# A change to a kernel

A Trainium2 kernel in raw Bass. Each change is traced through the code before it is run; then its result is given, and at the end why.

## The inputs

From the reference program:

~~~python
D_MODEL = 1024
BATCH = 1
SEQ = 256
DEPTH = 1
PLE_DIM = 256
SGU_CHUNK = 128
SGU_GROUPS = 8
SGU_WIDTH = D_MODEL
SGU_GROUP_DIM = SGU_WIDTH // SGU_GROUPS
ATT_HEADS = 16
HEAD_DIM = 64
ATT_WIDTH = ATT_HEADS * HEAD_DIM
MOBA_BLOCK = 256
MOBA_TOPK = 3
Q_CHUNK = 64
REL_BUCKETS = 32
REL_MAX_DIST = 1024
D_FF = 4 * D_MODEL
EPS = 1e-6
SPLITS = (SGU_WIDTH, SGU_WIDTH, ATT_WIDTH, ATT_WIDTH, ATT_WIDTH, D_MODEL, D_MODEL)
IN_COLS = sum(SPLITS)
_gather_blocks = jax.vmap(jax.vmap(lambda blocks, idx: blocks[idx]))
SSD_HEAD_DIM = 64
D_SSD = D_MODEL
SSD_HEADS = D_SSD // SSD_HEAD_DIM
SSD_GROUPS = 2
SSD_STATE = 128
CONV_K = 4
SSD_CHUNK = 128
CONV_CH = D_SSD + 2 * SSD_GROUPS * SSD_STATE
ATTN_HEAD_DIM = 64
D_ATTN = D_MODEL
ATTN_Q_HEADS = D_ATTN // ATTN_HEAD_DIM
ATTN_KV_HEADS = 2
Q_PER_KV = ATTN_Q_HEADS // ATTN_KV_HEADS
D_KV = ATTN_KV_HEADS * ATTN_HEAD_DIM
WINDOW = 128
ATTN_SCALE = ATTN_HEAD_DIM ** -0.5
D_MIX = D_SSD + D_ATTN
MOE_GROUPS = 8
TOP_K = 2
def setup_inputs(seed=0):
    out = dict(first_inputs(seed))
    for name, value in second_inputs(seed + 1).items():
        if name != "x":
            out[name + "_2"] = value
    return out
def setup_inputs(seed=0):
    import zlib
    import numpy as np
    out = dict(_drawn_inputs(seed))
    spreads = {}
    factors = {'ln_v_g': 3.988,
     'ln_v_b': 6.666,
     'norm_ple_g': 5.083,
     'conv_b_2': 2.727,
     'd_skip_2': 6.491,
     'ssd_norm_2': 3.778,
     'attn_sinks_2': 5.111,
     'attn_norm_2': 2.793,
     'norm_ffn_2': 4.178,
     'norm_final_2': 2.818}
    for name, (base, spread) in spreads.items():
        noise = np.random.default_rng([zlib.crc32(name.encode()), seed]).standard_normal(out[name].shape)
        drawn = base * np.exp(spread * noise) if base else spread * noise
        out[name] = __import__('jax').numpy.asarray(drawn.astype(out[name].dtype))
    for name, factor in factors.items():
        out[name] = (out[name] * factor).astype(out[name].dtype)
    return out
~~~

## The kernel

This version passes the check below. Parts that the changes do not touch are left out, as marked.

~~~python
from contextlib import ExitStack
import math
import numpy as np
import concourse.bass as bass
from concourse import mybir
F32 = mybir.dt.float32
F32R = mybir.dt.float32r
I32 = mybir.dt.int32
ALU = mybir.AluOpType
ACT = mybir.ActivationFunctionType
AX_X = mybir.AxisListType.X
P = 128
D = 1024
S = 256
MT = S // P
KT = D // P
HEADS, DH = 16, 64
# ... lines 18 to 24 left out
TAPS = 4
NE, EG = 64, 8
# ... lines 27 to 35 left out
Q_SCALE = DH ** -0.5
PANELS = ([("v", 0), ("v", 1), ("u", 0), ("u", 1), ("q", 0), ("q", 1), ("k", 0), ("k", 1),
# ... lines 38 to 42 left out
NP = len(PANELS)
AT = {panel: p for p, panel in enumerate(PANELS)}
# ... lines 45 to 60 left out
def program(nc, x_in, p_in, norm_mix_g, w_in, w_sgu, b_sgu, ln_v_g, ln_v_b, rel_bias, w_out, norm_ffn_g,
# ... lines 62 to 68 left out
    def panel_source(kind, j):
# ... lines 70 to 78 left out
        if kind in ("ff2", "wo2"):
            w, rows, half = {"ff2": w_ff2, "wo2": w_out_2}[kind], D * (j // 2), 512 * (j % 2)
# ... lines 81 to 87 left out
    with ExitStack() as ctx:
# ... lines 89 to 99 left out
        raw, w_split, h_both, _, heT, pick_r, pick_g, put, gates_seen, slots, hT = in_turn(
# ... lines 101 to 105 left out
        hid_hi, hid_lo, _, merged_lo, t_hi, t_lo, xeT, _, minus_ident, scales, h_e, y_lo, y_hi, areas = in_turn(
# ... lines 107 to 115 left out
        ident = sb("ident", [P, P])
# ... lines 117 to 124 left out
        stats = sb("stats", [P, 16])
# ... lines 126 to 135 left out
        def area(n, k=1):
            return areas[:, n:n + k, :].rearrange("p a n -> p (a n)")
        def rows_area(n):
            return area(n).rearrange("p (m c) -> p m c", m=MT)
        def cols_area(n, tiles=KT):
# ... lines 141 to 155 left out
        p_rows = area(8)[:, 1024:1536].rearrange("p (m c) -> p m c", m=MT)
        pT_hi, pT_lo = hid_hi[:, 0:2, :], hid_lo[:, 0:2, :]
        p_proj = rows_area(9)
        gate_rows = rows_area(5)
        q2T, xraw, xc, sz = (cols_area(0), area(1, 2)[:, 0:CT * (S + TAPS - 1)].rearrange("p (c t) -> p c t", c=CT),
                             area(3, 2)[:, 0:CT * S].rearrange("p (c t) -> p c t", c=CT), rows_area(5))
        scale_row = area(6)[:, 0:S]
        xtok, xdt, y, att = rows_area(6), rows_area(7), rows_area(8), rows_area(9)
        k2T = area(4)[:, 1024:1280]
# ... lines 165 to 170 stand in the diff
        cbm = sb("cbm_all", [P, 512])[:, :].rearrange("p (m g l) -> p m g l", m=MT, g=2)
        dts = dts_all[:, :].rearrange("p (n m h) -> p n m h", n=16, m=MT)
        t_all = rows_area(1)
        gains = rows_area(5)
        routerw = area(4)[:, 512:512 + KT * (EG + NE)].rearrange("p (k n) -> p k n", k=KT)
        pick = pick_r[:, :, :, :].bitcast(F32)
        diagonals = scales[:, 0:MT * P].rearrange("p (m c) -> p m c", m=MT)
        gate_of_slot = stats[:, 12:13]
        logits = area(3)[:, 0:144].rearrange("p (m e) -> p m e", m=MT)
# ... lines 180 to 193 left out
        banks = [four_banks[b // 4][:, b % 4, :] for b in range(8)]
# ... lines 195 to 200 left out
        w_rounded, w_ready = sem("w_rounded"), sem("w_ready")
# ... lines 202 to 207 left out
        squares, mean_ready, root_ready, rstd_ready = sem("squares"), sem("mean_ready"), sem("root_ready"), sem("rstd_ready")
        xn_a, xn_d, turned, hT_a, hT_d = sem("xn_by_scalar"), sem("xn_by_vector"), sem("turned"), sem("hT_by_scalar"), sem("hT_by_vector")
# ... lines 210 to 215 left out
        merged, x_ready, hid_squared, hid_rounded, hid_ready = (sem("merged"), sem("x_ready"), sem("hid_squared"),
# ... lines 217 to 221 left out
        x_turned, xtok_a, xtok_d, xdt_ready = sem("x_turned"), sem("xtok_by_scalar"), sem("xtok_by_vector"), sem("xdt_ready")
# ... lines 223 to 230 left out
        sums_stored, sums_spread, skipped = sem("sums_stored"), [sem(f"sums_spread_{m}") for m in range(MT)], sem("skipped")
        diag_made, diag_taken, xde_ready, state_made, state_ready, off_made = (sem("diag_made"), sem("diag_taken"), sem("xde_ready"),
                                                                               sem("state_made"), sem("state_ready"), sem("off_made"))
        y_gated = sem("y_gated")
        t_made, t_rounded, t_ready, routed, route_max, route_exp, marks_ready, ranks_made, marks_done = (
            sem("t_made"), sem("t_rounded"), sem("t_ready"), sem("routed"), sem("route_max"), sem("route_exp"), sem("marks_ready"), sem("ranks_made"), sem("marks_done"))
        pair_landed = {(w, half): sem(f"{w}_{half}_landed") for w in ("gate", "odd_gate", "up", "down")
# ... lines 238 to 242 left out
        left_made, half_projected, half_added = sem("left_made"), sem("half_projected"), sem("half_added")
# ... lines 244 to 249 left out
        downed, ye_a, ye_d, scattered = sem("downed"), sem("ye_by_scalar"), sem("ye_by_vector"), sem("scattered")
# ... lines 251 to 254 left out
        last_landed = {w: sem(f"last_quarter_of_{w}_landed") for w in ("up", "down")}
        def col(name, k):
            return cols[:, ROWS[name][0] + k:ROWS[name][0] + k + 1]
        def linker(eng, step):
            count = [0]
            def link(ins):
                count[0] += 1
                ins.then_inc(step, 1)
                eng.wait_ge(step, count[0])
# ... lines 264 to 290 left out
        def parts(p):
            k, n = shape(p)
            n += HEADS if PANELS[p][0] == "kv2" else 0
            return [w_split[:, 1 - p % 2, i, 0:k * n].rearrange("p (k n) -> p k n", k=k) for i in range(2)]
        def expert_panel(w, e, odd):
            s = {"up": 0, "down": 2, "gate": 4}[w] + e
            place = area(6 + 2 * e, 2) if w == "gate" and not odd else slots[:, s, :]
            return place.rearrange("p (k n) -> p k n", k=4 if w == "down" else 8)
        TURNS = [(xn, "norm_mix_g"), (None, None), (x, "norm_ffn_g"), (x, "norm_ple_g"),
                 (x, "norm_mix_2"), (att, "attn_norm"), (y, "ssd_norm"), (x, "norm_ffn_2")]
        T_MIX, T_MERGED, T_FFN, T_PLE, T_MIX2, T_ATT, T_SSD, T_FFN2 = range(8)
        def turns_before(t):
            return 4 * (t - (t > T_MERGED))
# ... lines 304 to 309 stand in the diff
        def turn_bank(t, b):
            if t in (T_FFN, T_MIX2):
                return banks[pair_of(AT["wo" if t == T_FFN else "pg", b // 2]) + b % 2]
            if t == T_PLE:
                return banks[2 - pair_of(AT["pg", 0]) + b % 2]
            if t == T_MIX:
                return banks[(5, 6, 7, 4)[b]]
            if t == T_ATT:
# ... lines 318 to 344 left out
        def _(sp):
            sp.dma_start(x[:, :, :], x_in[0].rearrange("(m p) c -> p m c", p=P)).then_inc(x_loaded, 16)
            for q in range(2 * NP):
                p, (kind, j) = q // 2, PANELS[q // 2]
                k = shape(p)[0] // 2
                if q >= RAW:
                    sp.wait_ge(w_ready, q - RAW + 1)
                rows, source = slice(k * (q % 2), k * (q % 2) + k), panel_source(kind, j)
                if kind == "q2":
                    for group in range(2):
                        sp.dma_start(loaded(q)[:, :, S * group:S * group + S], source[group][:, rows, :]).then_inc(landed[q % RAW], 16)
                elif loads(q) == 2:
                    for e in range(2):
                        sp.dma_start(loaded(q)[DH * e:DH * e + DH], source[e][:, rows, :]).then_inc(landed[q % RAW], 16)
                else:
                    sp.dma_start(loaded(q), source[:, rows, :]).then_inc(landed[q % RAW], 16)
                if q == 0:
                    load_rows(sp, ("norm_mix_2", "conv_w", "conv_b", "ssd_norm", "attn_norm", "norm_ffn_2"))
                if q == 1:
                    sp.dma_start(table[0:BUCKETS, :], rel_bias).then_inc(table_loaded, 16)
                    sp.dma_start(area(6)[0:BUCKETS + 1, 0:LINE], bucket_of_line).then_inc(table_loaded, 16)
                    sp.dma_start(w_s, w_sgu[0].rearrange("g t s -> t g s")).then_inc(ws_loaded, 16)
                if q == 3:
                    sp.dma_start(ln_vecs[:, 0, :], ln_v_g.to_broadcast([P, D])).then_inc(ln_loaded, 16)
                    sp.dma_start(ln_vecs[:, 1, :], ln_v_b.to_broadcast([P, D])).then_inc(ln_loaded, 16)
                    sp.dma_start(b_row.rearrange("p g t -> p (g t)"),
                                 b_sgu.rearrange("a g t -> a (g t)").to_broadcast([P, D])).then_inc(ln_loaded, 16)
                if q == 11:
                    for n, v in enumerate((dt_bias, a_log, d_skip, attn_sinks)):
                        sp.dma_start(heads4[:, n, :], v.to_broadcast([P, HEADS])).then_inc(heads_loaded, 16)
                    sp.dma_start(dtw[:, :, :], columns(w_in_2, 2560, HEADS)).then_inc(dtw_loaded, 16)
            def load(w, i, pair, odd, beyond, closing=False):
                weights, used = {"gate": (w_gate, gated), "up": (w_up, upped), "down": (w_down, downed)}[w]
                tokens = [None if beyond is None else tokens_of(pair, e) for e in range(2)]
# ... lines 379 to 404 stand in the diff
                def next_load(w, i):
                    load(w, first + i, i, i % 2, beyond)
                with sp.Fori(0, EARLY // 2) as j:
                    for n in (0, 1):
                        for w, ahead in (("gate", 2), ("up", 1), ("down", 1)):
                            load(w, 2 * j + n + ahead + first, 2 * j + n + ahead, (n + ahead) % 2, beyond)
                for i in (EARLY + 1, EARLY + 2):
                    next_load("up", i)
                    next_load("gate", i + 1)
                    next_load("down", i)
                next_load("up", EARLY + 3)
                next_load("down", EARLY + 3)
                for i in range(EARLY + 4, PAIRS - 1):
                    next_load("gate", i)
                    next_load("up", i)
                    next_load("down", i)
# ... lines 421 to 429 stand in the diff
            with sp.If(fullest > SLOTS):
                with sp.Fori(1, PASSES) as r:
                    for w in ("gate", "up", "down"):
                        load(w, r * PAIRS, 0, 0, r * SLOTS)
                    load("gate", r * PAIRS + 1, 1, 1, r * SLOTS)
                    rest_of_pass(r * PAIRS, r * SLOTS)
            for m in range(MT):
                sp.wait_ge(out_ready, m + 1)
                sp.dma_start(out[0, P * m:P * m + P, 512:], xn[:, m, 512:]).then_inc(out_stored, 16)
                if m == 0:
                    sp.wait_ge(out_by_scalar, 1)
                    sp.dma_start(out[0, 0:P, 0:512], xn[:, 0, 0:512]).then_inc(out_stored, 16)
            sp.wait_ge(out_stored, 32 * MT)
        @block.gpsimd
        def _(pool):
# ... lines 445 to 472 left out
            for half in range(2):
                at = slice(512 * half, 512 * half + 512)
                pool.wait_ge(x_ready, X_MLP + 2 * half + 2)
# ... lines 476 to 479 left out
            pool.wait_ge(turned, turns_before(T_MIX2) + 4)
            pool.wait_ge(rstd_ready, 5)
            for m in range(MT):
                nc.gpsimd.tensor_scalar(x[:, m, :], xg[:, m, :], stats[:, 8 + m:9 + m], 1.0, ALU.mult, ALU.mult).then_inc(x_ready, 1)
# ... lines 484 to 510 left out
            for m in range(MT):
                nc.gpsimd.tensor_tensor(y[:, m, :].rearrange("p (h d) -> p h d", h=HEADS), xtok[:, m, :].rearrange("p (h d) -> p h d", h=HEADS),
                                        heads4[:, 2, :].unsqueeze(2).to_broadcast([P, HEADS, DH]), ALU.mult).then_inc(skipped, 1)
            pool.wait_ge(y_gated, MT + 1)
            pool.dma_start(gains[:, 0, :], norm_ffn_2.to_broadcast([P, D])).then_inc(gains_loaded, 16)
            pool.dma_start(gains[:, 1, :], norm_final.rearrange("(a n) -> a n", a=1).to_broadcast([P, D])).then_inc(gains_loaded, 16)
            pool.dma_start(routerw[:, :, 0:EG], columns(w_router_group, 0, EG)).then_inc(router_loaded, 16)
            pool.dma_start(routerw[:, :, EG:], columns(w_router_expert, 0, NE)).then_inc(router_loaded, 16)
            nc.gpsimd.tensor_copy(above_b, above[:, :]).then_inc(flags_made, 1)
            nc.gpsimd.tensor_copy(ones_b, ones[:, :]).then_inc(flags_made, 1)
# ... lines 521 to 528 stand in the diff
                    nc.gpsimd.tensor_tensor(to, row, gain, ALU.mult).then_inc(t_made, 1)
        @block.scalar
        def _(act):
            link = linker(act, act_step)
            act_ = nc.scalar.activation
            def sum_squares(src, n, squared, first=0):
                for i in range(D // n):
                    part = slice(n * i, n * i + n)
                    last = act_(squared[:, 0, part], src[:, 0, part], ACT.Square,
                                accum_out=stats[:, first + i:first + i + 1])
# ... lines 539 to 542 left out
            def norm(t, n_stats):
                norms[0] += 1
                act.wait_ge(mean_ready, norms[0])
                act_(stats[:, 4:4 + n_stats], stats[:, 4:4 + n_stats], ACT.Sqrt).then_inc(root_ready, 1)
            def norm_x(ready, count, squared):
                load_roots()
                act.wait_ge(ready, count)
# ... lines 550 to 552 left out
            def turn(t, places=range(4)):
                _, gain = TURNS[t]
                for b in places:
                    act.wait_ge(turned, turns_before(t) + b + 1)
                    for k in (2 * b, 2 * b + 1):
                        psum = turn_bank(t, b)[:, S * (k % 2):S * (k % 2) + S]
                        last = act_((hT if t == T_FFN2 else h_hi)[:, k, :], psum, ACT.Copy, scale=col(gain, k) if gain else 1.0)
                    last.then_inc(hT_a, 1)
# ... lines 561 to 572 left out
            def empty(kind, j):
                p = AT[kind, j]
                act.wait_ge(panel_done, p + 1)
                for b, engine in enumerate(EMPTIED_BY[kind]):
# ... lines 577 to 580 left out
                    tiles = slice(4 * j + 2 * b, 4 * j + 2 * b + 2)
                    if kind == "v":
                        ins = act_(v_rows[:, b, half], bank[:, :], ACT.Gelu_apprx_tanh)
                    elif kind in ("ga", "gb"):
                        dst = {"ga": sgaT, "gb": sgbT}[kind][:, tiles, :]
                        ins = act_(dst.rearrange("p k t -> p (k t)"), bank[:, :], ACT.Tanh, scale=0.5)
                    elif kind == "pg":
                        ins = act_(gate_rows[:, b, half], bank[:, :], ACT.Sigmoid, scale=stats[:, 8 + b:9 + b])
                    elif kind == "z":
                        ins = act_(sz[:, b, half], bank[:, :], ACT.Silu if j else ACT.Copy, scale=mix_scale[:, b:b + 1])
                    elif kind == "q2":
                        ins = act_(q2T[:, 4 * j + 2 * b:4 * j + 2 * b + 2, :].rearrange("p k t -> p (k t)"), bank[:, :], ACT.Copy,
                                   scale=Q_SCALE)
                    elif kind == "va":
                        ins = act_(va[:, b, half], bank[:, :], ACT.Copy)
                    elif kind == "kv2":
                        act.wait_ge(row_ready, 1)
                        for m in range(MT):
                            at = (P + HEADS) * m
                            act_(dts[:, 15, m], bank[:, at + P:at + P + HEADS], ACT.Copy, scale=mix_scale[:, m:m + 1])
                            ins = act_(v2[:, m, :], bank[:, at:at + P], ACT.Copy, scale=mix_scale[:, m:m + 1])
                    elif kind == "xbc":
                        ins = act_(xraw[:, 4 * j + 2 * b:4 * j + 2 * b + 2, TAPS - 1:],
                                   bank[:, :].rearrange("p (c t) -> p c t", c=2), ACT.Copy)
                    ins.then_inc(emptied_a, 1)
# ... lines 606 to 626 left out
            def head_exp(n):
# ... lines 628 to 630 left out
                act_(soft[:, b, late], soft[:, b, late], ACT.Exp, bias=peak[:, n % 4, 0:1], scale=sign,
                     accum_out=head_sum[:, n % 4, 0:1])
                last = act_(soft[:, b, early], soft[:, b, early], ACT.Exp, bias=peak[:, n % 4, 1:2], scale=sign,
                            accum_out=head_sum[:, n % 4, 1:2])
# ... lines 635 to 666 left out
            for b in range(4):
# ... lines 668 to 670 left out
                source, hi, _ = halves_of_rows(q, b % 2)
# ... lines 672 to 754 left out
            act.wait_ge(x_ready, X_PLE)
# ... lines 756 to 760 left out
            act.wait_ge(mean_ready, norms[0])
# ... lines 762 to 767 left out
            act_(dts[:, 2], dts[:, 1], ACT.Exp, scale=-1.0).then_inc(dt_exp, 1)
# ... lines 769 to 801 left out
            for b in (1, 3):
                act.wait_ge(x_turned, b + 1)
                act_(xtok[:, b // 2, 512:1024], x_turn_bank(b)[:, :], ACT.Copy).then_inc(xtok_a, 1)
# ... lines 805 to 813 left out
            act.wait_ge(w_rounded, 2 * AT["wo2", 3] + 1)
            split(2 * AT["wo2", 3] + 1)
            act.wait_ge(heads_kept, 2 * HEADS)
            for half in range(2):
                last = act_(softT_flat[:, 0:512], att[:, 0, 512 * half:512 * half + 512], ACT.Square,
                            accum_out=stats[:, 2 * half:2 * half + 1])
# ... lines 820 to 824 left out
            for g in range(SSD_G):
                last = act_(state[:, 512 * g:512 * g + 512], banks[FIRST + g][:, :], ACT.Copy)
            last.then_inc(state_ready, 1)
            load_roots()
            norms[0] += 1
            act.wait_ge(mean_ready, norms[0])
            act_(stats[:, 4:6], stats[:, 4:6], ACT.Sqrt).then_inc(root_ready, 1)
            act.wait_ge(rstd_ready, norms[0])
# ... lines 833 to 839 stand in the diff
            turn(T_SSD, (2, 3))
            split(2 * AT["wo2", 1])
# ... lines 842 to 853 stand in the diff
            for m in range(MT):
                last = act_(diagonals[:, m, :], ident[:, :], ACT.Copy, scale=stats[:, 8 + m:9 + m])
            last.then_inc(t_rounded, 1)
            for m in range(MT):
                act.wait_ge(t_made, 3 + m)
                act_(t_hi[:, m, :], t_all[:, m, :], ACT.Copy, scale=stats[:, 8 + m:9 + m]).then_inc(t_rounded, 1)
            for n in range(2 * MT):
                act.wait_ge(left_made, n + 1)
                act_(t_lo[:, n // 2, 512 * (n % 2):512 * (n % 2) + 512], banks[LEFT[n]][:, :], ACT.Copy).then_inc(t_ready, 1)
# ... lines 863 to 865 left out
            def gather(couple, half, bank=0):
                act.wait_ge(gathered, 4 * couple + 2 * half + 1)
                act_(xeT[:, 4 * half:4 * half + 2].rearrange("p k o s -> p (k o s)"), banks[bank][:, :], ACT.Copy).then_inc(xe_a, 1)
            def experts(couple, odd, first=False, last=False):
# ... lines 870 to 878 left out
                act_(heT[:, :, :].rearrange("p c s -> p (c s)"), banks[2][:, :], ACT.Copy).then_inc(heT_ready, 1)
                act.wait_ge(put_turned, i + 1)
                if not first:
                    act.wait_ge(ye_d, i)
                act_(gates_seen[:, :], banks[3][:, 0:S], ACT.Copy, accum_out=gate_of_slot).then_inc(gate_kept, 1)
# ... lines 884 to 886 left out
                for half in range(2):
# ... lines 888 to 892 left out
                    act_(to, banks[half][:, :], ACT.Copy, scale=gate_of_slot).then_inc(ye_a, 1)
# ... lines 894 to 904 left out
            with act.If(fullest > SLOTS):
# ... lines 906 to 914 left out
                act.wait_ge(scattered, PAIRS * PASSES)
# ... lines 916 to 921 left out
            act.wait_ge(scattered, PAIRS)
            act_(area(6)[:, 1024:1536], banks[7][:, :], ACT.Square, accum_out=stats[:, 3:4]).then_inc(squares, 1)
            norm(None, MT)
            act.wait_ge(rstd_ready, norms[0])
            for m in range(MT):
                act.wait_ge(half_gained, m + 1)
                act_(xn[:, m, 0:512], xn[:, m, 0:512], ACT.Copy, scale=stats[:, 8 + m:9 + m]).then_inc(out_by_scalar, 1)
# ... lines 929 to 931 left out
        def _(pe):
            mm, turn_tile = nc.tensor.matmul, nc.tensor.transpose
# ... lines 934 to 937 left out
            def turn(t, places=range(4)):
                src, _ = TURNS[t]
                for b in places:
                    for k in (2 * b, 2 * b + 1):
                        for m in range(MT):
                            at = S * (k % 2) + P * m
                            last = turn_tile(turn_bank(t, b)[:, at:at + P], src[:, m, P * k:P * k + P], ident[:, :])
                    last.then_inc(turned, 1)
            def hT_ready(t, k=KT - 1):
                pe.wait_ge(hT_d, 4 * t + k // 2 + 1)
            def product(psum, a, a_at, b, b_at, start, stop, shared=False):
                for n, (i, j) in enumerate(((0, 0), (0, 1), (1, 0))):
                    last = mm(psum, a[i][a_at], b[j][b_at], start=(start and n == 0), stop=(stop and n == 2),
                              skip_group_check=shared)
                return last
            h = (h_hi, h_lo)
            every = slice(None)
# ... lines 955 to 1012 left out
            def score_pair(j):
                if j:
                    pe.wait_ge(scores_taken, 2 * j)
                rows = [slice(DH * e, DH * e + DH) for e in range(2)]
# ... lines 1017 to 1208 left out
            def score_pair_2(j):
                pe.wait_ge(scores_taken, HEADS + 2 * j)
                rows = [slice(DH * e, DH * e + DH) for e in range(2)]
# ... lines 1212 to 1232 left out
            def project_out(j, first, last_one, quarters=range(4), fresh=None):
                p = AT["wo2", j]
                for k in (k for c in quarters for k in (2 * c, 2 * c + 1)):
# ... lines 1236 to 1239 left out
                    for m in range(MT):
                        ins = product(banks[4 + 2 * m + j % 2][:, :], h, (every, k, slice(P * m, P * m + P)),
                                      parts(p), (every, k, every), first and k == 0, last_one and k == KT - 1)
                if quarters[-1] == 3:
                    ins.then_inc(panel_done, 1)
# ... lines 1245 to 1270 left out
            def diagonal(m):
                pe.wait_ge(xdt_ready, 1)
# ... lines 1273 to 1279 left out
                last.then_inc(diag_made, 1)
# ... lines 1281 to 1285 left out
            pe.wait_ge(xde_ready, 1)
# ... lines 1287 to 1298 left out
            def project_state(j, group, fresh=None):
                p = AT["wo2", j]
                pe.wait_ge(w_ready, 2 * p + group + 1)
                for k in range(4 * group, 4 * group + 4):
                    if fresh is not None and k % 2 == 0:
                        hT_ready(fresh, k)
                    for m in range(MT):
                        ins = product(banks[4 + 2 * m + group][:, :], h, (every, k, slice(P * m, P * m + P)),
                                      parts(p), (every, k, every), k % 4 == 0, k % 4 == 3)
                ins.then_inc(half_projected, 1)
            pe.wait_ge(y_gated, 2)
            turn(T_SSD, (0, 1))
            pe.wait_ge(y_gated, 3)
            turn(T_SSD, (2, 3))
            pe.wait_ge(att_added, 2)
            project_state(0, 0, T_SSD)
            pe.wait_ge(att_added, 4)
            project_state(0, 1, T_SSD)
            pe.wait_ge(half_added, 2)
# ... lines 1318 to 1336 stand in the diff
                return last
            keep_rows(0, 1)
            pe.wait_ge(flags_made, 3)
            pe.wait_ge(t_rounded, 1)
            for m in range(MT):
                pe.wait_ge(t_made, 3 + m)
                for half in range(2):
                    part, bank = slice(512 * half, 512 * half + 512), banks[LEFT[2 * m + half]]
# ... lines 1345 to 1351 left out
                    mm(bank[:, :], minus_ident[:, :], t_hi[:, m, part], start=False, stop=True).then_inc(left_made, 1)
# ... lines 1353 to 1358 left out
            mm(ranks[:, 2 * NE:3 * NE], ones_b, marks[:, 1, :], start=False, stop=True).then_inc(ranks_made, 1)
# ... lines 1360 to 1369 left out
            def scatter_half(half, m, closing=False):
                for y in (y_hi, y_lo):
                    last = mm(banks[4 + 2 * m + half][:, :], put[:, m, :], y[:, 512 * half:512 * half + 512],
                              start=False, stop=closing and y is y_lo, skip_group_check=reopened[0])
                return last
# ... lines 1375 to 1385 stand in the diff
                for m in range(MT):
                    last = scatter_half(0, m, True)
                last.then_inc(half_scattered, 1)
                pe.wait_ge(ye_a, 4 * final + 4)
                scatter_whole(1, 0).then_inc(row_scattered, 1)
                scatter_whole(1, 1).then_inc(scattered, 1)
            def experts(couple, odd, first_one=False, last_one=False):
                i = 2 * couple + odd
                pe.wait_ge(xe_a, 2 * couple + 2)
                pe.wait_ge(xe_d, 2 * couple + 2)
# ... lines 1396 to 1405 stand in the diff
                        elif k % 4 == 0:
                            pe.wait_ge(pair_landed[w, k // 4], 32 * (i + 1))
                        if k == 6 and w == "up" and odd and last_one:
                            pe.wait_ge(last_landed[w], 2 * (couple + 1))
                        for e in range(2):
                            last = mm(bank[SLOTS * e:SLOTS * e + SLOTS, :], xeT[:, k, odd, SLOTS * e:SLOTS * e + SLOTS],
                                      expert_panel(w, e, odd)[:, k, :], start=(k == 0), stop=(k == KT - 1))
                        if k % 4 == 3:
                            last.then_inc(done, 1)
                if not first_one and not (odd and last_one):
                    pe.wait_ge(ye_a, 2 * i)
                    pe.wait_ge(ye_d, i)
                if odd and not last_one:
                    pe.wait_ge(picked, couple + 2)
# ... lines 1420 to 1425 stand in the diff
                last.then_inc(he_turned, 1)
                pe.wait_ge(picked_g, couple + 1)
                for m in range(MT):
                    last = turn_tile(banks[3][:, P * m:P * m + P], pick_g[:, m, 2 * odd:2 * odd + 2, :].rearrange("p e s -> p (e s)"),
                                     ident[:, :])
                last.then_inc(put_turned, 1)
                if odd and not last_one:
# ... lines 1433 to 1440 stand in the diff
                    pe.wait_ge(xe_d, 2 * couple + 4)
                pe.wait_ge(pair_landed["down", 0], 32 * (i + 1))
                def down(c, half):
                    for e in range(2):
                        last = mm(banks[half][SLOTS * e:SLOTS * e + SLOTS, :], heT[:, c, SLOTS * e:SLOTS * e + SLOTS],
                                  expert_panel("down", e, odd)[:, c, 512 * half:512 * half + 512],
# ... lines 1447 to 1451 left out
                down(1, 1).then_inc(downed, 1)
                pe.wait_ge(pair_landed["down", 1], 32 * (i + 1))
                if odd and last_one:
                    for half in range(2):
                        down(2, half)
                    pe.wait_ge(last_landed["down"], 2 * (couple + 1))
                    down(3, 0).then_inc(half_downed, PAIRS // 2)
                    down(3, 1).then_inc(downed, 1)
                else:
# ... lines 1461 to 1463 left out
                    down(3, 1).then_inc(downed, 1)
# ... lines 1465 to 1494 left out
        def _(dve):
            link = linker(dve, dve_step)
            tt, ts, stt = nc.vector.tensor_tensor, nc.vector.tensor_scalar, nc.vector.scalar_tensor_tensor
# ... lines 1498 to 1505 left out
            def rstd(n_stats, width, in_halves=False, between=()):
# ... lines 1507 to 1510 left out
                ts(stats[:, 4:4 + n_stats], stats[:, 0:n_stats], 1.0 / width, EPS, ALU.mult, ALU.add).then_inc(mean_ready, 1)
# ... lines 1512 to 1515 left out
            def turn(t, places=range(4)):
                _, gain = TURNS[t]
                for b in places:
                    if t == T_FFN2:
                        dve.wait_ge(turned, turns_before(t) + b + 1)
                    else:
                        dve.wait_ge(hT_a, 4 * t + b + 1)
                    for k in (2 * b, 2 * b + 1):
                        psum = turn_bank(t, b)[:, S * (k % 2):S * (k % 2) + S]
                        if t == T_FFN2:
                            last = ts(hT[:, k, :], psum, col(gain, k), None, ALU.mult)
                        elif gain:
                            last = stt(h_lo[:, k, :], psum, col(gain, k), h_hi[:, k, :], ALU.mult, ALU.subtract)
                        else:
                            last = tt(h_lo[:, k, :], psum, h_hi[:, k, :], ALU.subtract)
                    last.then_inc(hT_d, 1)
# ... lines 1532 to 1555 left out
            def empty(kind, j):
                p = AT[kind, j]
                dve.wait_ge(panel_done, p + 1)
                for b, engine in enumerate(EMPTIED_BY[kind]):
# ... lines 1560 to 1563 left out
                    if kind == "q2":
                        ins = ts(q2T[:, 4 * j + 2 * b:4 * j + 2 * b + 2, :].rearrange("p k t -> p (k t)"), bank[:, :], Q_SCALE, None,
                                 ALU.mult)
                    elif kind == "va":
                        ins = copy(va[:, b, half], bank[:, :])
                    elif kind == "wo":
                        ins = tt(x[:, b, half], bank[:, :], x[:, b, half], ALU.add)
                    elif kind == "kv2":
                        ins = tt(k2T, bank[:, 0:S], scale_row, ALU.mult)
                    elif kind == "xbc":
                        ins = tt(xraw[:, 4 * j + 2 * b:4 * j + 2 * b + 2, TAPS - 1:],
# ... lines 1575 to 1577 left out
            def add_high(kind, j):
                before = emptied("a", AT[kind, j] - 1)
                for b in range(2):
# ... lines 1581 to 1583 left out
                    if kind == "q":
                        ins = stt(to, high, Q_SCALE, to, ALU.mult, ALU.add)
                    else:
                        ins = tt(to, high, to, ALU.add)
# ... lines 1588 to 1617 left out
            def gate_mixed(half):
                dve.wait_ge(emptied_a, emptied("a", AT["ga", half]))
                dve.wait_ge(ya_ready, 4)
                tiles = slice(4 * half, 4 * half + 4)
                flat = lambda v: v[:, tiles, :].rearrange("p k t -> p (k t)")
                link(stt(flat(uT), flat(sgaT), 1.0, flat(uT), ALU.add, ALU.mult))
            def merge(first, last_one):
                dve.wait_ge(heads_kept, 2 * last_one)
                tiles = slice(first, last_one)
                tt(sgbT[:, tiles, :], sgbT[:, tiles, :], uT[:, tiles, :], ALU.add).then_inc(merged, 1)
            def split_merged(first, last_one, groups):
                dve.wait_ge(hT_a, 4 * T_MERGED + last_one // 2)
                tiles = slice(first, last_one)
# ... lines 1631 to 1686 left out
            for i in range(4):
                dve.wait_ge(sgu_mixed, i + 1)
                mixed, tiles = area(9)[:, 512 * i:512 * i + 512], slice(2 * i, 2 * i + 2)
# ... lines 1690 to 1877 left out
            last.then_inc(xdt_ready, 1)
# ... lines 1879 to 1882 left out
            dve.wait_ge(xdt_ready, 1)
            tt(by_head(xde), by_head(xdt[:, 0, :]), spread(dts[:, 9, 0]), ALU.mult).then_inc(xde_ready, 1)
# ... lines 1885 to 1890 left out
            def add_diagonal(m, half):
                dve.wait_ge(diag_made, m + 1)
                dve.wait_ge(skipped, m + 1)
                part = y[:, m, 512 * half:512 * half + 512]
                tt(part, banks[SECOND + half][:, :], part, ALU.add).then_inc(diag_taken, 1)
            def gate(m, *halves):
# ... lines 1897 to 1901 left out
            def add_state(j, group):
                dve.wait_ge(half_projected, 2 * j + group + 1)
                if group:
                    dve.wait_ge(half_added, 2 * j + 2)
                for m in range(MT):
                    part = x[:, m, 512 * j:512 * j + 512]
                    stt(part, banks[4 + 2 * m + group][:, :], stats[:, 8 + 2 * m + group:9 + 2 * m + group], part, ALU.mult, ALU.add)\
                        .then_inc(x_ready if group else half_added, 1)
            def add_att(half):
                dve.wait_ge(x_ready, X_OUT1)
                dve.wait_ge(panel_done, AT["wo2", 2 + half] + 1)
                for m in range(MT):
                    part = x[:, m, 512 * half:512 * half + 512]
                    stt(part, banks[4 + 2 * m + half][:, :], att_scale[:, m:m + 1], part, ALU.mult, ALU.add).then_inc(att_added, 1)
# ... lines 1916 to 1932 left out
            ts(stats[:, 4:6], stats[:, 0:2], 1.0 / D, EPS, ALU.mult, ALU.add).then_inc(mean_ready, 1)
# ... lines 1934 to 1943 left out
            dve.wait_ge(skipped, 2)
# ... lines 1945 to 1950 left out
            gate(0, 0, 1)
            add_att(0)
            for half in range(2):
                add_diagonal(1, half)
                gate(1, half)
# ... lines 1956 to 1962 stand in the diff
            add_att(1)
            split(2 * AT["wo2", 0] + 1)
            turn(T_SSD, (2, 3))
            split(2 * AT["wo2", 1])
            dve.wait_ge(root_ready, norms[0])
            recip(stats[:, 8:12], stats[:, 4:8]).then_inc(rstd_ready, 1)
            dve.wait_ge(rstd_ready, norms[0])
            add_state(0, 0)
            split(2 * AT["wo2", 1] + 1)
# ... lines 1972 to 1979 stand in the diff
            for m in range(MT):
                last = ts(logits[:, m, :], banks[m][:, 0:72], stats[:, 8 + m:9 + m], None, ALU.mult)
            last.then_inc(logits_kept, 1)
            dve.wait_ge(logits_kept, 1)
            experts_only = slice(1, 9)
            scores = logits.rearrange("p m (g e) -> p m g e", e=EG)
            rows = lambda v: v.rearrange("p m g e -> p (m g) e")
            row = lambda v: v.rearrange("p m g -> p (m g)")
            every = [P, MT * 9, EG]
# ... lines 1989 to 2043 left out
            def experts(couple, at_pair, odd, first=False, last=False):
# ... lines 2045 to 2056 left out
                if not first:
                    dve.wait_ge(scattered, i)
# ... lines 2059 to 2134 left out
~~~

## The check

Each version is built for the chip and then run in the instruction-level simulator with its race detector on. The run must end, and the outputs must be finite and agree with the reference within bounds. A version can fail by a data race, a semaphore race, a deadlock, NaN or inf, wrong values, a read of memory that it has not written, or a refusal by the build. The simulator fills memory that was never written with NaN and refuses most reads of bytes that still belong to an earlier tile. The race detector takes semaphore waits and drains, with what follows from them, as order. Queue order serves between TensorE's matmuls and transposes, except in the row-tile case below; on another engine it does not order a compute instruction's write after an earlier compute instruction's read, whatever the distance. It also counts as data races, when nothing orders them, two engines on one PSUM bank and 32-partition quadrant, reads included; two matmuls from different row tiles of one tiling mode into one bank and quadrant; and two Pool instructions in which different Q7 cores both read or both write the same 16 partitions, the cores being counted from each operand's start partition. A wait on an engine's compute instruction covers its earlier compute instructions. Most reads of SBUF or PSUM bytes last written under another tensor's name are refused, padding included.

## Change 1, to the kernel above

~~~diff
--- before.py
+++ after.py
@@ -165,6 +165,7 @@
         v2 = area(4)[:, 1536:1792].rearrange("p (m c) -> p m c", m=MT)
         b_tok = area(4)[:, 1792:2048].rearrange("p (g n) -> p g n", g=2)
         decay = [area(1 - m).rearrange("p (h l) -> p h l", h=HEADS) for m in range(MT)]
+        squared = area(1).rearrange("p (n c) -> p n c", n=2 * MT)
         sums_rows = area(8)[0:HEADS, 0:S]
         state = area(2)[:, 0:1024]
         xde = area(2)[:, 1024:2048]
@@ -304,6 +305,7 @@
         LEFT = (2, 0, 1, 2)
         BESIDE_2 = (("xbc", 1), ("xbc", 2), ("z", 0), ("z", 1))
         FIRST, SECOND = pair_of(AT["z", 0]), pair_of(AT["z", 1])
+        ATT_NORM = 6
         X_MLP, X_PLE, X_OUT1, X_MIX2, X_MOE = 4, 8, 10, 14, 18
         SPLIT_BESIDE = ((0, 1), (2,), (3,), (4,), (5,), (6,), (7,), (8,))
         SPLIT_AT = (0, 1, 4, 5, 8, 9, 12, 13)
@@ -379,26 +381,22 @@
                 rows = 2 if w == "down" else 4
                 for piece in range(3 if closing else 2):
                     half = min(piece, 1)
-                    if not isinstance(i, int) or (w == "gate" and i > 1) or (w != "gate" and i > 0):
+                    if not isinstance(i, int) or i > 0:
                         sp.wait_ge(used, 2 * i - (3 if w == "gate" else 1) + half)
                     part = slice(rows * half, rows * half + rows)
                     if closing and half:
                         part = slice(rows * (piece + 1) // 2, rows * (piece + 2) // 2)
                     landed_now = last_landed[w] if piece == 2 else pair_landed["odd_gate" if w == "gate" and odd else w, half]
                     for e in range(2):
-                        if isinstance(i, int) and (w, i) == ("gate", 0):
-                            sp.wait_ge(turned, turns_before(T_SSD) + 4)
-                            sp.wait_ge(mean_ready, 7)
-                        elif isinstance(i, int) and (w, i, e) == ("up", 0, 0):
-                            sp.wait_ge(w_ready, 2 * NP)
-                        elif isinstance(i, int) and (w, i, e) in (("up", 0, 1), ("down", 0, 0)):
-                            sp.wait_ge(half_projected, 2)
-                        elif isinstance(i, int) and (w, i) in (("down", 0), ("gate", 1)):
-                            sp.wait_ge(half_projected, 4)
                         cond = {} if beyond is None else {"cond": tokens[e] > beyond}
                         sp.dma_start(expert_panel(w, e, odd)[:, part, :],
                                      weights[0, 2 * pair + e].rearrange("(p k) n -> p k n", p=P)[:, part, :],
                                      **cond).then_inc(landed_now, 16)
+            def first_load(w, odd, e, half):
+                rows = 2 if w == "down" else 4
+                part = slice(rows * half, rows * half + rows)
+                sp.dma_start(expert_panel(w, e, odd)[:, part, :], {"gate": w_gate, "up": w_up, "down": w_down}[w][0, 2 * odd + e]
+                             .rearrange("(p k) n -> p k n", p=P)[:, part, :]).then_inc(pair_landed["odd_gate" if odd else w, half], 16)
             def tokens_of(pair, e):
                 return sp.value_load(count_i[0:1, bass.ds(2 * pair + e, 1)], min_val=0, max_val=S)
             def rest_of_pass(first, beyond):
@@ -421,9 +419,37 @@
                 next_load("gate", PAIRS - 1)
                 for w in ("up", "down"):
                     load(w, first + PAIRS - 1, PAIRS - 1, 1, beyond, closing=True)
-            for w in ("gate", "up", "down"):
-                load(w, 0, 0, 0, None)
-            load("gate", 1, 1, 1, None)
+            sp.wait_ge(xdt_ready, 1)
+            sp.wait_ge(skipped, MT)
+            first_load("gate", 0, 0, 0)
+            sp.wait_ge(turned, turns_before(T_ATT) + 4)
+            sp.wait_ge(mean_ready, ATT_NORM)
+            first_load("gate", 0, 1, 1)
+            sp.wait_ge(xde_ready, 1)
+            sp.wait_ge(diag_made, MT)
+            first_load("gate", 0, 0, 1)
+            sp.wait_ge(turned, turns_before(T_SSD) + 4)
+            sp.wait_ge(mean_ready, ATT_NORM + 1)
+            first_load("gate", 0, 1, 0)
+            sp.wait_ge(w_ready, 2 * NP - 2)
+            first_load("up", 0, 0, 1)
+            sp.wait_ge(half_projected, 1)
+            first_load("up", 0, 1, 1)
+            sp.wait_ge(w_ready, 2 * NP - 1)
+            first_load("up", 0, 1, 0)
+            sp.wait_ge(w_ready, 2 * NP)
+            first_load("up", 0, 0, 0)
+            sp.wait_ge(half_projected, 2)
+            first_load("down", 0, 0, 0)
+            first_load("down", 0, 1, 0)
+            first_load("down", 0, 0, 1)
+            sp.wait_ge(half_projected, 3)
+            first_load("down", 0, 1, 1)
+            first_load("gate", 1, 0, 1)
+            sp.wait_ge(half_projected, 4 + MT - 1)
+            first_load("gate", 1, 0, 0)
+            first_load("gate", 1, 1, 0)
+            first_load("gate", 1, 1, 1)
             sp.wait_ge(marks_done, 1)
             fullest = sp.value_load(count_i[0:1, NE:NE + 1], min_val=0, max_val=S)
             rest_of_pass(0, 0)
@@ -521,8 +547,8 @@
             nc.gpsimd.tensor_scalar(minus_ident[:, :], ident[:, :], -1.0, 1.0, ALU.mult, ALU.mult).then_inc(flags_made, 1)
             pool.wait_ge(gains_loaded, 32)
             for half in range(2):
-                pool.wait_ge(x_ready, X_OUT1 + 2 * half + 2)
                 for m in range(MT):
+                    pool.wait_ge(x_ready, X_OUT1 + 2 * half + m + 1)
                     to, row, gain = (v.rearrange(order, k=KT)[:, :, 64 * half:64 * half + 64]
                                      for v, order in ((t_all[:, m, :], "t (k p) -> t k p"), (x[:, m, :], "t (p k) -> t k p"),
                                                       (gains[:, 0, :], "t (p k) -> t k p")))
@@ -833,7 +859,7 @@
             for m, g in ((0, 0), (0, 1), (1, 0)):
                 act.wait_ge(y_gated, m + 1)
                 part = slice(512 * g, 512 * g + 512)
-                last = act_(xtok[:, m, part], y[:, m, part], ACT.Square, accum_out=stats[:, 2 * m + g:2 * m + g + 1])
+                last = act_(squared[:, 2 * m + g, :], y[:, m, part], ACT.Square, accum_out=stats[:, 2 * m + g:2 * m + g + 1])
             last.then_inc(squares, 1)
             turn(T_SSD, (0, 1))
             split(2 * AT["wo2", 0] + 1)
@@ -842,12 +868,16 @@
             norm(T_SSD, 4)
             split(2 * AT["wo2", 1] + 1)
             load_roots()
-            for half in range(2):
-                turn(T_FFN2, (2 * half + 1,))
-                for m in range(MT):
-                    part = slice(512 * half, 512 * half + 512)
-                    last = act_(rows_area(2)[:, m, part], x[:, m, part], ACT.Square,
-                                accum_out=stats[:, 2 * half + m:2 * half + m + 1])
+            turn(T_FFN2, (1,))
+            for m in range(MT):
+                act_(rows_area(2)[:, m, 0:512], x[:, m, 0:512], ACT.Square, accum_out=stats[:, m:m + 1])
+            _, ffn_gain = TURNS[T_FFN2]
+            for m in range(MT):
+                act.wait_ge(turned, turns_before(T_FFN2) + 3 + m)
+                for k in (6, 7):
+                    last = act_(hT[:, k, P * m:P * m + P], banks[2 + m][:, P * (k - 4):P * (k - 4) + P], ACT.Copy, scale=col(ffn_gain, k))
+                last.then_inc(hT_a, 1)
+                last = act_(rows_area(2)[:, m, 512:], x[:, m, 512:], ACT.Square, accum_out=stats[:, 2 + m:3 + m])
             last.then_inc(squares, 1)
             norm(T_FFN2, MT)
             act.wait_ge(rstd_ready, norms[0])
@@ -1318,19 +1348,32 @@
             project_state(1, 0)
             pe.wait_ge(x_ready, X_OUT1 + 2)
             turn(T_FFN2, (0, 1))
-            project_state(1, 1)
+            def turn_rows(m):
+                pe.wait_ge(x_ready, X_OUT1 + 3 + m)
+                for k in range(4, KT):
+                    last = turn_tile(banks[2 + m][:, P * (k - 4):P * (k - 4) + P], x[:, m, P * k:P * k + P], ident[:, :])
+                last.then_inc(turned, 1)
+            last_panel = AT["wo2", 1]
+            pe.wait_ge(w_ready, 2 * last_panel + 2)
+            for m in range(MT):
+                for k in range(4, KT):
+                    if (m, k) == (1, 6):
+                        turn_rows(0)
+                    ins = product(banks[5 + 2 * m][:, :], h, (every, k, slice(P * m, P * m + P)),
+                                  parts(last_panel), (every, k, every), k == 4, k == KT - 1)
+                ins.then_inc(half_projected, 1)
             pe.wait_ge(router_loaded, 32)
-            def route(half):
-                pe.wait_ge(hT_d, 4 * T_FFN2 + half + 1)
-                pe.wait_ge(hT_a, 4 * T_FFN2 + half + 1)
-                for m in range(MT):
-                    for k in range(4 * half, 4 * half + 4):
-                        last = mm(banks[m][:, 0:72], hT[:, k, P * m:P * m + P], routerw[:, k, :], start=(k == 0), stop=(k == KT - 1))
+            def route(m, half, ready):
+                pe.wait_ge(hT_d, 4 * T_FFN2 + ready)
+                pe.wait_ge(hT_a, 4 * T_FFN2 + ready)
+                for k in range(4 * half, 4 * half + 4):
+                    last = mm(banks[m][:, 0:72], hT[:, k, P * m:P * m + P], routerw[:, k, :], start=(k == 0), stop=(k == KT - 1))
                 return last
-            route(0)
-            pe.wait_ge(x_ready, X_MIX2)
-            turn(T_FFN2, (2, 3))
-            route(1).then_inc(routed, 1)
+            route(0, 0, 1)
+            route(1, 0, 1)
+            turn_rows(1)
+            route(0, 1, 2)
+            route(1, 1, 3).then_inc(routed, 1)
             def keep_rows(*places):
                 for b in places:
                     last = mm(banks[4 + b][:, :], ident[:, :], x[:, b // 2, 512 * (b % 2):512 * (b % 2) + 512], start=True, stop=False)
@@ -1375,11 +1418,12 @@
             def scatter_whole(half, m):
                 return mm(banks[4 + 2 * m + half][:, :], put[:, m, :].bitcast(F32), h_e[:, :],
                           start=False, stop=True, skip_group_check=reopened[0])
-            def scatter():
-                for m in range(MT):
+            def scatter(tiles=range(MT)):
+                for m in tiles:
                     for half in range(2):
                         last = scatter_half(half, m)
-                last.then_inc(scattered, 1)
+                if tiles[-1] == MT - 1:
+                    last.then_inc(scattered, 1)
             def last_scatter(final):
                 pe.wait_ge(put_ready, 2 * final + 2)
                 pe.wait_ge(ye_d, 2 * final + 2)
@@ -1396,10 +1440,6 @@
                 for w, bank, done in (("gate", banks[2], gated), ("up", banks[3], upped)):
                     if w == "up" and not first_one:
                         pe.wait_ge(put_ready, i)
-                    if w == "up" and odd and last_one:
-                        pe.wait_ge(ye_a, 2 * i)
-                        pe.wait_ge(ye_d, i)
-                        scatter()
                     for k in range(KT):
                         if k % 4 == 0 and w == "gate":
                             pe.wait_ge(pair_landed["odd_gate" if odd else w, k // 4], 32 * (couple + 1))
@@ -1420,6 +1460,10 @@
                     gather(couple + 1, 0)
                 if not odd and not first_one:
                     scatter()
+                if odd and last_one:
+                    pe.wait_ge(ye_a, 2 * i)
+                    pe.wait_ge(ye_d, i)
+                    scatter((0,))
                 pe.wait_ge(he_ready, i + 1)
                 for c in range(4):
                     last = turn_tile(banks[2][:, P * c:P * c + P], h_e[:, :].rearrange("s (p c) -> s c p", c=4)[:, c, :], ident[:, :])
@@ -1433,8 +1477,8 @@
                     pe.wait_ge(xe_a, 2 * couple + 3)
                     pe.wait_ge(xe_d, 2 * couple + 3)
                     gather(couple + 1, 1)
-                if odd and not last_one:
-                    scatter()
+                if odd:
+                    scatter((1,) if last_one else range(MT))
                 pe.wait_ge(heT_ready, i + 1)
                 if odd and not last_one:
                     pe.wait_ge(xe_a, 2 * couple + 4)
@@ -1956,7 +2000,7 @@
             turn(T_SSD, (0, 1))
             dve.wait_ge(y_gated, 3)
             part = y[:, 1, 512:]
-            link(nc.vector.tensor_tensor_reduce(xtok[:, 1, 512:], part, part, 1.0, 0.0, ALU.mult, ALU.add, stats[:, 3:4]))
+            link(nc.vector.tensor_tensor_reduce(squared[:, 3, :], part, part, 1.0, 0.0, ALU.mult, ALU.add, stats[:, 3:4]))
             norms[0] += 1
             dve.wait_ge(squares, norms[0])
             ts(stats[:, 4:8], stats[:, 0:4], 2.0 / D, EPS, ALU.mult, ALU.add).then_inc(mean_ready, 1)
@@ -1972,8 +2016,16 @@
             add_state(0, 1)
             turn(T_FFN2, (0,))
             add_state(1, 0)
-            add_state(1, 1)
-            turn(T_FFN2, (2,))
+            _, ffn_gain = TURNS[T_FFN2]
+            for m in range(MT):
+                dve.wait_ge(half_projected, 4 + m)
+                dve.wait_ge(half_added, 3 + m)
+                part = x[:, m, 512:]
+                stt(part, banks[5 + 2 * m][:, :], stats[:, 9 + 2 * m:10 + 2 * m], part, ALU.mult, ALU.add).then_inc(x_ready, 1)
+                dve.wait_ge(turned, turns_before(T_FFN2) + 3 + m)
+                for k in (4, 5):
+                    last = ts(hT[:, k, P * m:P * m + P], banks[2 + m][:, P * (k - 4):P * (k - 4) + P], col(ffn_gain, k), None, ALU.mult)
+                last.then_inc(hT_d, 1)
             rstd(MT, D, in_halves=True)
             dve.wait_ge(consts_made, 1)
             dve.wait_ge(routed, 1)
~~~

### Trace

1. The hunks, in order.
 - `squared`: a new view of `area(1)`, 2*MT = 4 blocks of 512 columns.
 - `ATT_NORM = 6`.
 - `load`: the special waits for pair 0 are dropped, and `first_load` is added (expert panels, `pair_landed`).
 - SP: the first pair's loads are spelled out, each behind waits on `xdt_ready`, `skipped`, `turned`, `mean_ready`, `xde_ready`, `diag_made`, `w_ready`, `half_projected`.
 - Pool: the `x_ready` wait moves into the row loop.
 - ACT: the `y` squares now write `squared`; the T_FFN2 turn of the second half now goes by rows out of `banks[2 + m]`.
 - PE: the last projection is unrolled with `turn_rows` inside it; `route` is split per m.
 - PE: `scatter` takes tiles; the last pair's scatter moves after the up projection.
 - DVE: the last square writes `squared`; `add_state(1, 1)` and `turn(T_FFN2, (2,))` become a loop over rows.

2. `squared` shares `area(1)` with `decay[0]` and `t_all`. Could Pool write `t_all` while ACT still writes squares?
 - ACT ends with `last.then_inc(squares, 1)`, and DVE does `dve.wait_ge(squares, norms[0])` before `mean_ready`. DVE's own square is linked.
 - `x_ready` 11 and 12 come from `add_state(0, 1)`, later on DVE. Pool's first write waits for `X_OUT1 + 0 + 0 + 1` = 11, so it follows the squares.
 - The last readers of `decay[0]` are in lines left out. ACT's first square waits for `y_gated` 1, and DVE gates row 0 on work that includes its diagonal. The printed lines show no conflict.

3. Pool's finer waits. For half 0 the row m waits for 11 + m, and `add_state(0, 1)` increments once per m, giving 11 and 12. For half 1 it waits for 13 + m, and the new DVE loop increments once per m, giving 13 and 14 = `X_MIX2`. The operand takes columns p*8 + k with p in one half of 64, hence exactly the 512 columns of that half. This closes.

4. SP's counts.
 - `half_projected`: `project_state` gives 1, 2, 3 and the unrolled loop gives 4 and 5. SP waits 1, 2, 3, then 4 + MT - 1 = 5.
 - The increments on `pair_landed["gate", 0]`: e = 0 and e = 1 each add 16, so 32 as `experts` expects for couple 0. The same holds for gate 1, up, down and odd gate: each (e, half) appears once, 16 calls for 4 panels.
 - Could SP hold up something that PE needs for these waits? The last `landed` loads precede them in SP's program, and PE's next need from SP is the expert panels. No cycle appears.
 - `load` for i = 0 as an integer is no longer called in the first pass: `rest_of_pass(0, 0)` starts its gate at pair 2. Later passes call with i = r*PAIRS > 0, so they wait. For gate i = 1 the `i > 0` test would wait for -1 + half, but that call is gone.

5. Overwriting by gate panels. e = 0, half 0 covers 4*512 columns, if a `(k n)` area pair is 4096 columns: `area(6)`, which is `xtok`. Its readers `xdt` and Pool's skip are covered by `xdt_ready` and `skipped`, MT. Half 1 is `area(7)`, `xdt`, covered by `xde_ready` and `diag_made`. e = 1, half 1 is `area(9)`, `att`, covered by `turned` for T_ATT and by `mean_ready` 6 for the squares. e = 1, half 0 is `area(8)`, `y`, covered by `turned` for T_SSD and `mean_ready` 7. These moves explain why `squared` left `xtok`.
 - The slots aliased by up and down lie in `in_turn` lists that are left out, so they are not judged.

6. PE's unrolled projection. Banks 5 and 7 with `start` at k = 4. Were they read? `pe.wait_ge(x_ready, X_OUT1 + 2)` precedes, after `add_state(0, 1)`. k runs 4 to 7 as `project_state(1, 1)` did. At (1, 6), `turn_rows(0)` waits for `x_ready` 13, given by DVE after `half_projected` 4 (m = 0 finished before m = 1 began) and `half_added` 3 (`add_state(1, 0)` gives 3 and 4). No deadlock. `turn_rows` writes another bank (2), so the open group in bank 7 keeps its bits.

7. Counts on the turn. `turns_before(7)` = 24. `turn(T_FFN2, (0, 1))` gives 26, and `turn_rows(0)` and `turn_rows(1)` give 27 and 28. Both consumers wait 24 + 3 + m. `hT_a`: 28 + 1 from the b = 1 turn, then 30 and 31. `hT_d`: the same. `route` waits 29, 30, 31. The counts agree.

8. Who reads the turned rows? `turn_rows(m)` puts k = 4..7 into `banks[2 + m]` at columns 0, 128, 256, 384: 512 fp32, one whole 2 KiB bank, all 128 partitions.
 - ACT: `act.wait_ge(turned, turns_before(T_FFN2) + 3 + m)`, then for k in (6, 7) it reads `banks[2 + m][:, P * (k - 4):P * (k - 4) + P]`, columns 256 to 511.
 - DVE: `dve.wait_ge(turned, turns_before(T_FFN2) + 3 + m)`, then for k in (4, 5) it reads columns 0 to 255 of the same bank.
 - For m = 0 both wait for 27 and read bank 2; for m = 1 both wait for 28 and read bank 3. Does anything put one after the other?

9. Tracing order forward from ACT's read of bank 2: it increments `hT_a` to 30, which only `route(0, 1, 2)` on PE awaits. DVE's loop waits on `half_projected`, `half_added` and `turned`, never on `hT_a`.
 - Forward from DVE's read: it increments `hT_d` to 30, awaited by PE's `route` only. ACT's loop waits on `turned` alone.
 - Via PE: `turned` 28 comes from `turn_rows(1)`, which waits for `x_ready` 14. DVE issues that after its m = 0 read, so that read is ordered before ACT's m = 1 read, but that is another bank. PE's program reaches `route(0, 1, 2)` only after `turn_rows(1)`, and neither reader of bank 2 waits on that. For bank 3 no further wait lies between at all.
 - The two reads of each bank are therefore unordered. Disjoint columns do not help: the Trainium skill's PSUM page says that ScalarE and VectorE on one bank and quadrant collide, reads against reads included. The check counts the same.

10. The earlier scheme, for comparison. For T_FFN2 ACT took turns 1 and 3 and DVE 0 and 2, each whole `turn_bank`; for other turns DVE waits for `hT_a` before reading what ACT read. The new split by columns inside one bank has neither separation.

11. The rest, briefly. For the last pair, `scatter((0,))` follows `ye_a` 2*i and `ye_d` i; `scatter((1,))` follows the `he` transposes and increments `scattered` since `tiles[-1]` is 1. The `put_ready` wait still stands before up. Before `keep_rows(0, 1)` writes banks 4 and 5, PE has waited for `x_ready` 14. The left-over matmuls into bank 2 follow `route`'s waits for both readers. No second fault is seen.

12. Weighing: the semaphore counts, the deadlock paths and the panel overwrites shown close. ACT and DVE reading banks 2 and 3 with no wait between them is a bank conflict on every schedule as far as order goes, and it is met before the experts run. The forecast is a data race reported on PSUM bank 2 or 3.

Verdict before the run: it fails with a data race (chance of passing: 4 in 100).

### Result

The version failed with a data race.

~~~text
PsumBankConflict: PSUM bank conflict (core 0): Activation READ(banks0) and the earlier DVE READ(banks0) both use PSUM bank 2, partitions 0-31, and nothing orders them: the earlier instruction is DVE instruction #633 and engine Activation is only synchronized with DVE instructions through #631.
Prior Instruction I-10231 : DVE TensorScalarPtr out=[dt.float32@hT_set+1280:[[2048, 128], [1, 128]]] in=[dt.float32@banks0_set+1152:[[2048, 128], [1, 128]], dt.float32@cols_set+113:[[124, 128], [1, 1]]] op0=AluOpType.mult reverse0=False op1=AluOpType.bypass reverse1=False apply_transpose=False is_tensor_scalar_addr=False is_scalar_tensor_tensor=False is_tensor_tensor_scan=False negate_second_output=False  update:S[hT_by_vector]++1
Current Instruction I-3727 : ACT Activation wait:S[turned]>=27 out=[dt.float32@hT_set+1536:[[2048, 128], [1, 128]]] in=[dt.float32@banks0_set+1280:[[2048, 128], [1, 128]], 0, dt.float32@cols_set+114:[[124, 128], [1, 1]], 0] func=ActivationFunctionType.Copy 
~~~

## Trying a fix

Steps 8 and 9 found it. For m = 0 the DVE read at +1152 (k = 5) and the ACT read at +1280 (k = 6) are both in bank 2, and ACT's wait for `turned` 27 does not cover the DVE read. An ACT wait on `hT_d` 30 + m supplies the order for banks 2 and 3.

~~~diff
--- before.py
+++ after.py
@@ -875,4 +875,5 @@
             for m in range(MT):
                 act.wait_ge(turned, turns_before(T_FFN2) + 3 + m)
+                act.wait_ge(hT_d, 4 * T_FFN2 + 2 + m)
                 for k in (6, 7):
                     last = act_(hT[:, k, P * m:P * m + P], banks[2 + m][:, P * (k - 4):P * (k - 4) + P], ACT.Copy, scale=col(ffn_gain, k))
~~~

`hT_d` stands at 29 after DVE's turn 0, and its row copies make it 30 and 31, so each ACT read follows DVE's two reads of the same bank. DVE's loop waits for PE and its own counts, never for these ACT copies, so no cycle arises. PE still waits for both engines before the banks are reused. The remaining risk is a second fault in the moved panel loads, whose slot overlaps are left out, or in the last scatter. Chance of passing: 84 in 100.

The patched version passed the check.

The run confirms that the two `hT_d` waits order ACT's reads of banks 2 and 3 after DVE's; the patched version was not run on a chip. It cures the fault. It gives up the overlap of the two copies of a row, and ACT's square of the row waits too. A DVE wait on `hT_a` 30 + m would also serve. The row split and the moved loads stay.

## Why change 1 failed

The deciding rule, in the check and in the Trainium skill's PSUM page, is that two engines on one bank and quadrant conflict when nothing orders them, reads and disjoint columns included. Before the change, `turn` for T_FFN2 gave each engine whole places, DVE 0 and 2 and ACT 1 and 3, so the two never split one. On a chip, the harm comes when the reads overlap: that page measured ScalarE-read against VectorE-read raising `PSUM_COLLISION`, with mostly wrong data read.

The trace in hindsight. Steps 8 and 9 decided it. Step 2 on the readers of `decay[0]`, step 5 on the up and down slots, and step 10 on `turn_bank` for T_FFN2 rest on left-out lines. The patched version keeps the `squared` view, the respelled first loads and the moved scatter, so its pass closes the first two doubts for the simulator. Step 11 named no second fault, and the run showed none.

To carry over. When a change divides PSUM accesses between two engines, list the bank and the quadrants that each engine reads or writes between waits: disjoint columns of one bank and quadrant still need a wait, or the accesses must go to separate banks or quadrants.
